# A change to a kernel

A Trainium2 kernel in Tile. Each change is traced through the code before it is run; then its result is given, and at the end why.

## The inputs

From the reference program:

~~~python
D_MODEL = 1024
BATCH = 1
SEQ = 512
DEPTH = 2
GRID_W = 64
Q_BLOCK = 128
ROPE_THETA = 10000.0
EPS = 1e-6
GQA_HEADS = 8
GQA_KV_HEADS = 2
GQA_GROUP = GQA_HEADS // GQA_KV_HEADS
GQA_HEAD_DIM = 64
GQA_WIDTH = GQA_HEADS * GQA_HEAD_DIM
GQA_KV_WIDTH = GQA_KV_HEADS * GQA_HEAD_DIM
MLA_HEADS = 8
MLA_Q_RANK = 256
MLA_KV_RANK = 128
MLA_NOPE_DIM = 64
MLA_ROPE_DIM = 32
MLA_V_DIM = 64
MLA_QK_DIM = MLA_NOPE_DIM + MLA_ROPE_DIM
MLA_WIDTH = MLA_HEADS * MLA_V_DIM
MIX_WIDTH = GQA_WIDTH + MLA_WIDTH
IN_SIZES = (GQA_WIDTH, GQA_KV_WIDTH, GQA_KV_WIDTH, MLA_Q_RANK, MLA_KV_RANK + MLA_ROPE_DIM)
IN_WIDTH = sum(IN_SIZES)
IN_OFFSETS = tuple(int(v) for v in np.cumsum(IN_SIZES)[:-1])
MEM_TOKENS = 256
MEM_HEADS = 4
MEM_HEAD_DIM = 128
MEM_WIDTH = MEM_HEADS * MEM_HEAD_DIM
N_EXPERTS = 16
EXPERT_FF = 512
EC_CAPACITY_FACTOR = 2
kernel_name = "hybrid_gqa_mla_memxattn_ecmoe_encoder"
_drawn_inputs = setup_inputs
def setup_inputs(seed: int = 0) -> dict:
    key = jax.random.key(seed)
    ks = iter(jax.random.split(key, 32))
    L = DEPTH
    def w(shape, fan_in):
        return jax.random.normal(next(ks), shape, jnp.float32) * fan_in ** -0.5
    def gain(shape):
        return 1.0 + 0.02 * jax.random.normal(next(ks), shape, jnp.float32)
    return {
        "x": jax.random.normal(next(ks), (BATCH, SEQ, D_MODEL), jnp.float32),
        "mem": jax.random.normal(next(ks), (BATCH, MEM_TOKENS, D_MODEL), jnp.float32),
        "ln_mix": gain((L, D_MODEL)),
        "w_in": w((L, D_MODEL, IN_WIDTH), D_MODEL),
        "gqa_q_norm": gain((L, GQA_HEAD_DIM)),
        "gqa_k_norm": gain((L, GQA_HEAD_DIM)),
        "mla_q_norm": gain((L, MLA_Q_RANK)),
        "mla_kv_norm": gain((L, MLA_KV_RANK)),
        "w_q_b": w((L, MLA_Q_RANK, MLA_HEADS * MLA_QK_DIM), MLA_Q_RANK),
        "w_kv_b": w((L, MLA_KV_RANK, MLA_HEADS * (MLA_NOPE_DIM + MLA_V_DIM)), MLA_KV_RANK),
        "out_norm_gqa": gain((L, GQA_WIDTH)),
        "out_norm_mla": gain((L, MLA_WIDTH)),
        "w_o": w((L, MIX_WIDTH, D_MODEL), MIX_WIDTH),
        "ln_mem": gain((L, D_MODEL)),
        "ln_mem_kv": gain((L, D_MODEL)),
        "w_mem_q": w((L, D_MODEL, MEM_WIDTH), D_MODEL),
        "w_mem_kv": w((L, D_MODEL, 2 * MEM_WIDTH), D_MODEL),
        "w_mem_o": w((L, MEM_WIDTH, D_MODEL), MEM_WIDTH),
        "ln_ffn": gain((L, D_MODEL)),
        "w_router": w((L, D_MODEL, N_EXPERTS), D_MODEL),
        "w_gate": w((L, N_EXPERTS, D_MODEL, EXPERT_FF), D_MODEL),
        "w_up": w((L, N_EXPERTS, D_MODEL, EXPERT_FF), D_MODEL),
        "w_down": w((L, N_EXPERTS, EXPERT_FF, D_MODEL), EXPERT_FF),
        "ln_final": gain((D_MODEL,)),
    }
def setup_inputs(seed=0):
    import zlib
    import numpy as np
    out = dict(_drawn_inputs(seed))
    spreads = {}
    factors = {'gqa_q_norm': 4.102,
     'gqa_k_norm': 3.811,
     'mla_q_norm': 3.646,
     'out_norm_gqa': 3.047,
     'out_norm_mla': 3.247,
     'ln_mem': 8.0,
     'ln_mem_kv': 8.0,
     'ln_ffn': 3.802,
     'ln_final': 2.922}
    for name, (base, spread) in spreads.items():
        noise = np.random.default_rng([zlib.crc32(name.encode()), seed]).standard_normal(out[name].shape)
        drawn = base * np.exp(spread * noise) if base else spread * noise
        out[name] = __import__('jax').numpy.asarray(drawn.astype(out[name].dtype))
    for name, factor in factors.items():
        out[name] = (out[name] * factor).astype(out[name].dtype)
    return out
~~~

## The kernel

This version passes the check below. Parts that the changes do not touch are left out, as marked.

~~~python
from contextlib import ExitStack
import numpy as np
import concourse.bass as bass
import concourse.tile as tile
from concourse import mybir
from concourse._compat import with_exitstack
F32 = mybir.dt.float32
F32R = mybir.dt.float32r
AF = mybir.ActivationFunctionType
ALU = mybir.AluOpType
AX = mybir.AxisListType
PSUM = bass.MemoryType.PSUM
P = 128
D = 1024
S = 512
L = 2
NB = S // P
ND = D // P
EPS = 1e-6
NE = 16
CAP = 64
FF = 512
EW_KEEP = 2
EW_A = 20
EW_B = 8
P_BUFS = 5
B4 = 12
LA = 4
@with_exitstack
def kernel_body(ctx: ExitStack, tc: tile.TileContext, a: dict, out: bass.AP):
    nc = tc.nc
    const = ctx.enter_context(tc.tile_pool(name="const", bufs=1))
    ew = ctx.enter_context(tc.tile_pool(name="ew", bufs=EW_KEEP))
    ps = ctx.enter_context(tc.tile_pool(name="ps", bufs=8, space=PSUM))
    uid = [0]
    def nm(s):
        uid[0] += 1
        return f"{s}_{uid[0]}"
    def bank():
        return ps.tile([P, 512], F32, tag="ps", name=nm("ps"))
    x = const.tile([P, NB, D], F32, name="x")
    ident = const.tile([P, P], F32, name="ident")
    nc.sync.dma_start(ident, a["ident"])
    gains = const.tile([P, L, 43], F32, name="gains")
# ... lines 45 to 47 left out
    mhalf = const.tile([P, 16], F32, name="mhalf")
    nc.gpsimd.memset(mhalf, -0.5)
    ones = const.tile([P, 1], F32, name="ones")
    nc.gpsimd.memset(ones, 1.0)
    qkg = const.tile([P, L, 128], F32, name="qkg")
    rope_m = const.tile([P, 2, NB, 32], F32, name="rope_m")
    wr = const.tile([P, L, ND, NE], F32, name="wr")
    iota = const.tile([P, CAP], F32, name="iota")
    ident_r = const.tile([P, P], F32R, name="ident_r")
    def late_constants():
        nc.sync.dma_start(qkg, a["qkg"])
        nc.sync.dma_start(rope_m, a["rope_m"])
        nc.sync.dma_start(wr, a["wr"])
        nc.sync.dma_start(iota, a["iota"])
        nc.vector.tensor_copy(ident_r, ident)
    G_MIX, G_MEM, G_MKV, G_FFN, G_CQ, G_CKV, G_OG, G_OM = 0, 8, 16, 24, 32, 34, 35, 39
    def gain(l, base, i):
        return gains[:, l, base + i:base + i + 1]
    def rstd(pool, ss, n, width, tag="rs", eps=EPS):
        v = pool.tile([P, n], F32, tag=tag + "v", name=nm("var"), bufs=2)
        nc.vector.tensor_scalar(v, ss, 1.0 / width, eps, op0=ALU.mult, op1=ALU.add)
        r = pool.tile([P, n], F32, tag=tag, name=nm("rstd"), bufs=2)
        nc.gpsimd.tensor_tensor(out=r, in0=v, in1=mhalf[:, :n], op=ALU.pow)
        return r
    def split(dst_hi, dst_lo, src, scale=1.0):
        if isinstance(scale, float) and scale == 1.0:
            nc.scalar.copy(dst_hi, src)
            nc.vector.tensor_tensor(out=dst_lo, in0=src, in1=dst_hi.bitcast(F32), op=ALU.subtract)
        else:
            nc.scalar.activation(dst_hi, src, AF.Copy, scale=scale)
            nc.vector.scalar_tensor_tensor(out=dst_lo, in0=src, scalar=scale, in1=dst_hi.bitcast(F32),
                                           op0=ALU.mult, op1=ALU.subtract)
    class Weights:
        def __init__(self, pool, chunks):
            self.pool, self.chunks, self.made, self.i = pool, chunks, [], 0
        def make(self, ahead):
            while len(self.made) < min(self.i + ahead, len(self.chunks)):
                src, nk, n = self.chunks[len(self.made)]
                raw = self.pool.tile([P, 2, 512], F32, tag="raw", name=nm("raw"), bufs=3)
                hi = self.pool.tile([P, 2, 512], F32R, tag="whi", name=nm("whi"), bufs=2)
                lo = self.pool.tile([P, 2, 512], F32R, tag="wlo", name=nm("wlo"), bufs=2)
                nc.sync.dma_start(raw[:, :nk, :n], src)
                split(hi[:, :nk, :n], lo[:, :nk, :n], raw[:, :nk, :n])
                self.made.append((hi, lo))
        def get(self):
            self.make(2)
            self.i += 1
            return self.made[self.i - 1]
    def mm3(o, lh, ll, rh, rl, start, stop):
        nc.tensor.matmul(o, lh, rh, start=start, stop=False)
        nc.tensor.matmul(o, ll, rh, start=False, stop=False)
        nc.tensor.matmul(o, lh, rl, start=False, stop=stop)
    def square_sum(ss, src, n, scale=1.0):
        j = const.tile([P, 512], mybir.dt.bfloat16, tag="junk", name=nm("junk"), bufs=1)
        nc.scalar.activation(j[:, :n], src, AF.Square, scale=scale, accum_out=ss)
    class Norm:
        def __init__(self, src):
            self.src = src
            self.ss = const.tile([P, NB, 2], F32, tag="nss", name=nm("nss"), bufs=3)
            self.v = const.tile([P, NB], F32, tag="nv", name=nm("nv"), bufs=3)
            self.r = const.tile([P, NB], F32, tag="nr", name=nm("nr"), bufs=3)
        def half(self, b, n):
            square_sum(self.ss[:, b, n:n + 1], self.src(b)[:, n * 512:(n + 1) * 512], 512)
        def rstd(self, b):
            ss, v = self.ss[:, b, :], self.v[:, b:b + 1]
            nc.vector.tensor_scalar(v, ss[:, 0:1], 1.0 / D, EPS, op0=ALU.mult, op1=ALU.add)
            nc.vector.scalar_tensor_tensor(out=v, in0=ss[:, 1:2], scalar=1.0 / D, in1=v, op0=ALU.mult, op1=ALU.add)
            nc.gpsimd.tensor_tensor(out=self.r[:, b:b + 1], in0=v, in1=mhalf[:, :1], op=ALU.pow)
            return self.r[:, b:b + 1]
        def apply(self, b, dst):
            nc.vector.tensor_scalar(dst, self.src(b), self.rstd(b), None, op0=ALU.mult)
    def x_norm():
        return Norm(lambda b: x[:, b, :])
    def softmax_exp(pool, s, n, groups=1, scale=None):
        m = pool.tile([P, groups], F32, tag="smm", name=nm("smm"), bufs=6)
        nc.vector.tensor_reduce(out=m, in_=s.rearrange("p (g n) -> p g n", g=groups), axis=AX.X, op=ALU.max, negate=True)
        if scale is not None:
            nc.vector.tensor_scalar(m, m, scale, None, op0=ALU.mult)
        p = pool.tile([P, 512], F32, tag="P", name=nm("P"), bufs=P_BUFS)
        z = pool.tile([P, groups], F32, tag="smz", name=nm("smz"), bufs=6)
        for g in range(groups):
            nc.scalar.activation(p[:, g * n:(g + 1) * n], s[:, g * n:(g + 1) * n], AF.Exp,
                                 bias=m[:, g:g + 1], scale=1.0 if scale is None else scale,
                                 accum_out=z[:, g:g + 1])
        return p, z
    def softmax_div(pool, p, z, n, groups=1):
        rz = pool.tile([P, groups], F32, tag="smr", name=nm("smr"), bufs=6)
        nc.vector.reciprocal(out=rz, in_=z)
        for g in range(groups):
            pg = p[:, g * n:(g + 1) * n]
            nc.vector.tensor_scalar(pg, pg, rz[:, g:g + 1], None, op0=ALU.mult)
    ks2 = [[2 * i, 2 * i + 1] for i in range(4)]
    for l in range(L):
        core_s, mix_s = ExitStack(), ExitStack()
        cp = core_s.enter_context(tc.tile_pool(name=f"core{l}", bufs=1, reuse_waits="tile"))
        ap = mix_s.enter_context(tc.tile_pool(name=f"mix{l}", bufs=1, reuse_waits="tile"))
        def b4(shape, dt, n):
            return cp.tile(shape, dt, tag="b4", name=nm(n), bufs=B4)
        chunks = []
        for w, n in (("w_in_a", 384), ("w_in_b", 384), ("w_in_c", 416)):
            chunks += [(a[w][l, i], 2, n) for i in range(4)]
        chunks += [(a["w_q_b"][l, g], 2, 384) for g in range(2)]
        for g in range(2):
            chunks += [(a["w_o"][l, g, n, i], 2, 512) for n in range(2) for i in range(2)]
        for w in ("w_mem_k", "w_mem_v", "w_mem_q"):
            chunks += [(a[w][l, i], 2, 512) for i in range(4)]
        chunks += [(a["w_mem_o"][l, n, i], 2, 512) for n in range(2) for i in range(2)]
        W = Weights(cp, chunks)
        def gemm_tok(his, los, ks, n, mid=(), post=()):
            acc = [bank() for _ in range(NB)]
            nk = sum(len(k) for k in ks)
            for ci, kk in enumerate(ks):
                if ci in mid:
                    mid[ci]()
                wh, wl = W.get()
                for b in range(NB):
                    bs = slice(b * P, (b + 1) * P)
                    for j, k in enumerate(kk):
                        mm3(acc[b][:, :n], his[k][:, bs], los[k][:, bs], wh[:, j, :n], wl[:, j, :n], k == 0, k == nk - 1)
                if ci in post:
                    post[ci]()
            return acc
        def transposed(xn, nblk, base, kper):
            his, los = [], []
            for d in range(ND):
                if d % kper == 0:
                    th = b4([P, kper, nblk * P], F32R, "hTh")
                    tl = b4([P, kper, nblk * P], F32R, "hTl")
                pt = bank()
                for b in range(nblk):
                    nc.tensor.transpose(pt[:, b * P:(b + 1) * P], xn(b)[:, d * P:(d + 1) * P], ident)
                split(th[:, d % kper, :], tl[:, d % kper, :], pt[:, :nblk * P], gain(l, base, d))
                his.append(th[:, d % kper, :])
                los.append(tl[:, d % kper, :])
            return his, los
        def x_transposed(base):
            return transposed(lambda b: x[:, b, :], NB, base, 2)
        W.make(1)
        if l == 0:
            nc.sync.dma_start(x[:, :, 512:1024], xd[:, :, 512:1024])
        W.make(2)
        his, los = x_transposed(G_MIX)
        mix_norm, ev = x_norm(), ap.tile([P, NB], F32, tag="ev", name=nm("ev"))
        def mix_rstd():
            for b in range(NB):
                for n in range(2):
                    mix_norm.half(b, n)
                mix_norm.rstd(b)
            nc.vector.tensor_scalar(ev, mix_norm.v, EPS, None, op0=ALU.mult)
        tabs = {}
        def rope_tables():
            if l == 0:
                late_constants()
            rope_g = ap.tile([P, 2, NB, 64], F32, tag="rope", name=nm("rope_g"))
            nc.sync.dma_start(rope_g, a["rope_g"])
            for nme, goff, sc in (("q", 0, 0.125), ("k", 64, 1.0)):
                g1 = ap.tile([P, 64], F32, tag="g1" + nme, name=nm("g1"))
                nc.gpsimd.tensor_scalar(g1, qkg[:, l, goff:goff + 64], sc, None, op0=ALU.mult)
                tcos = ap.tile([P, NB, 64], F32, tag="tc" + nme, name=nm("tc"))
                tsin = ap.tile([P, NB, 64], F32, tag="ts" + nme, name=nm("ts"))
                nc.gpsimd.tensor_tensor(out=tcos, in0=rope_g[:, 0], in1=g1.unsqueeze(1).broadcast_to([P, NB, 64]),
                                        op=ALU.mult)
                for hf in range(2):
                    o = slice(hf * 32, hf * 32 + 32)
                    i = slice(32 - hf * 32, 64 - hf * 32)
                    nc.gpsimd.tensor_tensor(out=tsin[:, :, o], in0=rope_g[:, 1, :, o],
                                            in1=g1[:, i].unsqueeze(1).broadcast_to([P, NB, 32]), op=ALU.mult)
                tabs[nme] = (tcos, tsin)
        qk = ap.tile([P, NB, 768], F32, tag="u12", name=nm("qk"))
        vg = ap.tile([P, NB, 128], F32, tag="vg", name=nm("vg"))
        cq = ap.tile([P, NB, 416], F32, tag="cq", name=nm("cq"))
        def rope_heads(pt, b, dst, nh, tab):
            w = nh * 64
            j = ap.tile([P, 384], F32, tag="rsq", name=nm("rsq"))
            nc.scalar.square(j[:, :w], pt)
            ss = ap.tile([P, 8], F32, tag="rss", name=nm("rss"), bufs=2)
            nc.vector.tensor_reduce(out=ss[:, :nh], in_=j[:, :w].rearrange("p (h d) -> p h d", d=64), axis=AX.X,
                                    op=ALU.add)
            r = rstd(ap, ss[:, :nh], nh, 64, tag=f"rr{nh}", eps=ev[:, b:b + 1])
            tcos, tsin = tab
            pv = pt.rearrange("p (h d) -> p h d", d=64)
            t1 = ap.tile([P, 384], F32, tag="rt1", name=nm("rt1"), bufs=2)
            t1v = t1[:, :w].rearrange("p (h d) -> p h d", d=64)
            nc.vector.tensor_tensor(out=t1v, in0=pv, in1=tcos[:, b:b + 1, :].broadcast_to([P, nh, 64]), op=ALU.mult)
            t2 = ap.tile([P, 384], F32, tag="rt2", name=nm("rt2"), bufs=2)
            t2v = t2[:, :w].rearrange("p (h d) -> p h d", d=64)
            for hf in range(2):
                o = slice(hf * 32, hf * 32 + 32)
                i = slice(32 - hf * 32, 64 - hf * 32)
                nc.vector.tensor_tensor(out=t2v[:, :, o], in0=pv[:, :, i],
                                        in1=tsin[:, b:b + 1, o].broadcast_to([P, nh, 32]), op=ALU.mult)
            nc.gpsimd.tensor_tensor(out=t1[:, :w], in0=t1[:, :w], in1=t2[:, :w], op=ALU.add)
            for d in dst:
                nc.vector.tensor_tensor(out=d, in0=t1v, in1=r.unsqueeze(2).broadcast_to([P, nh, 64]), op=ALU.mult)
        def q_cols(b, h0, nh):
            return [qk[:, b, h0 * 64:(h0 + nh) * 64].rearrange("p (h d) -> p h d", d=64)]
        acc_a = gemm_tok(his, los, ks2, 384, post={0: lambda: (rope_tables(), mix_rstd())})
        acc_b = gemm_tok(his, los, ks2, 384, post={
            b: lambda b=b: rope_heads(acc_a[b][:, 0:384], b, q_cols(b, 0, 6), 6, tabs["q"]) for b in range(NB)})
        def evac_b(b):
            kc = qk[:, b, 512:768].rearrange("p (h r d) -> p h r d", h=2, r=2)
            rope_heads(acc_b[b][:, 128:256], b, [kc[:, :, r, :] for r in range(2)], 2, tabs["k"])
            rope_heads(acc_b[b][:, 0:128], b, q_cols(b, 6, 2), 2, tabs["q"])
            nc.scalar.activation(vg[:, b, :], acc_b[b][:, 256:384], AF.Copy, scale=mix_norm.r[:, b:b + 1])
        class Unit:
            pass
        def stage_a(u):
            u.p, u.z = softmax_exp(cp, u.pair.score(u.r, u.qb), S)
        def stage_a2(u):
            softmax_div(cp, u.p, u.z, S)
        def stage_b(u):
            if u.w % 4 == 0:
                u.pair.pt = [b4([P, NB, 256], F32, "PT") for _ in range(2)]
            u.pt = u.pair.pt
            pt = bank()
            for tb in range(NB):
                nc.tensor.transpose(pt[:, tb * P:(tb + 1) * P], u.p[:, tb * P:(tb + 1) * P], ident)
            qs = slice(u.qb % 2 * P, u.qb % 2 * P + P)
            nc.scalar.copy(u.pt[u.r][:, :, qs], pt.rearrange("p (t q) -> p t q", t=NB))
        def stage_c(u):
            if u.w % 4 != 3:
# ... lines 269 to 273 left out
            for tb in range(NB):
                for r in range(2):
                    nc.tensor.matmul(o[r * 64:r * 64 + 64, qs], u.pair.v(r, tb), u.pt[r][:, tb, :],
                                     start=tb == 0, stop=tb == NB - 1)
            if u.w == 7:
                u.pair.grp.add(o)
        class Group:
            def __init__(self, gbase, norm=None):
                self.gbase, self.norm, self.h, self.l, self.sq = gbase, norm, [], [], None
            def add(self, o):
                t = b4([P, 2, S], F32R, "oT")
                split(t[:, 0, :], t[:, 1, :], o, gain(l, self.gbase, len(self.h)))
                self.h.append(t[:, 0, :])
                self.l.append(t[:, 1, :])
                s2 = ap.tile([P, S], F32, tag="osq", name=nm("osq"), bufs=2)
                nc.scalar.square(s2, o)
                if self.sq is None:
                    self.sq = s2
                else:
                    nc.gpsimd.tensor_tensor(out=self.sq, in0=self.sq, in1=s2, op=ALU.add)
            def block(self, n, b):
                if b == 0:
                    self.w = [W.get() for _ in range(2)]
                acc = bank()
                bs = slice(b * P, (b + 1) * P)
                for k in range(4):
                    wh, wl = self.w[k // 2]
                    mm3(acc, self.h[k][:, bs], self.l[k][:, bs], wh[:, k % 2, :], wl[:, k % 2, :], k == 0, k == 3)
                if n == 0 and b == 0:
                    pss = bank()
# ... lines 304 to 307 left out
                xs = x[:, b, n * 512:(n + 1) * 512]
                nc.vector.scalar_tensor_tensor(out=xs, in0=acc, scalar=self.r[:, b:b + 1], in1=xs,
                                               op0=ALU.mult, op1=ALU.add)
                if self.norm is not None:
                    self.norm.half(b, n)
            def pieces(self):
                return [lambda n=n, b=b: self.block(n, b) for n in range(2) for b in range(NB)]
        class Pair:
            pass
# ... lines 317 to 321 left out
        def prep_kk():
            kk = ap.tile([P, 2, 2, S], F32R, tag="k8", name=nm("kk"), bufs=2)
            st["kk"] = kk
            for h in range(2):
                pk = bank()
                for b in range(NB):
                    nc.tensor.transpose(pk[:, b * P:(b + 1) * P], qk[:, b, 512 + h * P:512 + h * P + P], ident)
                split(kk[:, h, 0, :], kk[:, h, 1, :], pk)
        def prep_q(hp):
            pq = bank()
            for b in range(NB):
                nc.tensor.transpose(pq[:, b * P:(b + 1) * P], qk[:, b, hp * P:(hp + 1) * P], ident)
            t = ap.tile([P, 2, S], F32R, tag="qm4", name=nm("qs"), bufs=4)
            for r in range(2):
                split(t[r * 64:r * 64 + 64, r, :], t[64 - r * 64:128 - r * 64, r, :], pq[r * 64:r * 64 + 64, :])
            st["q", hp] = t
        def pair_g(hp):
            pr = Pair()
            t, kk, kvh = st["q", hp], st["kk"], hp // 2
            def score(r, qb):
                s = bank()
                for i in range(2):
                    nc.tensor.matmul(s, t[:, r, qb * P:(qb + 1) * P], kk[:, kvh, i, :], start=i == 0, stop=i == 1)
                return s
            pr.score, pr.v, pr.grp = score, (lambda r, tb: vg[:, tb, kvh * 64:kvh * 64 + 64]), grp_g
            return pr
        def kr_rows():
            km = ap.tile([P, 2, 2, S], F32R, tag="k8", name=nm("km"), bufs=2)
            pt = bank()
            for b in range(NB):
                nc.tensor.transpose(pt[:96, b * P:(b + 1) * P], cq[:, b, 320:416], ident)
            for i in range(2):
                split(km[64:96, i, 0, :], km[64:96, i, 1, :], pt[64:96, :])
            st.setdefault("km", []).append(km)
        def mla_t():
            st["cqh"], st["cql"] = [], []
            for d in range(2):
                pt = bank()
                for b in range(NB):
                    nc.tensor.transpose(pt[:, b * P:(b + 1) * P], cq[:, b, d * P:(d + 1) * P], ident)
                t = b4([P, 2, S], F32R, "cqT")
                split(t[:, 0, :], t[:, 1, :], pt, gain(l, G_CQ, d))
                st["cqh"].append(t[:, 0, :])
                st["cql"].append(t[:, 1, :])
            ckvT = b4([P, 2, S], F32R, "ckvT")
            pt = bank()
            for b in range(NB):
                nc.tensor.transpose(pt[:, b * P:(b + 1) * P], cq[:, b, 256:384], ident)
            split(ckvT[:, 0, :], ckvT[:, 1, :], pt, gain(l, G_CKV, 0))
            st["ckvT"] = ckvT
        def mla_q(g, b):
            if g == 0 and b == 0:
                st["qm"] = ap.tile([P, NB, 8, 96], F32, tag="u12", name=nm("qm"))
# ... lines 375 to 377 left out
            wh, wl = st["wq"]
            acc = bank()
            bs = slice(b * P, (b + 1) * P)
            for k in range(2):
                mm3(acc[:, :384], st["cqh"][k][:, bs], st["cql"][k][:, bs], wh[:, k, :384], wl[:, k, :384], k == 0, k == 1)
            av = acc[:, 0:384].rearrange("p (h d) -> p h d", d=96)
            dst = qm[:, b, g * 4:g * 4 + 4, :]
            rq = st["rq"][:, b:b + 1]
            nc.scalar.activation(dst[:, :, 0:64], av[:, :, 0:64], AF.Copy, scale=rq)
            t1 = ap.tile([P, 4, 32], F32, tag="mt1", name=nm("mt1"), bufs=2)
            t2 = ap.tile([P, 4, 32], F32, tag="mt2", name=nm("mt2"), bufs=2)
# ... lines 389 to 394 left out
        def mla_kv_load():
            st["kvraw"] = b4([P, 2, 512], F32, "kvraw")
            nc.sync.dma_start(st["kvraw"], a["w_kv_b"][l])
        def mla_kv():
            wkh = b4([P, 2, 512], F32R, "wk")
            wvh = b4([P, 2, 512], F32R, "wv")
            raw = st["kvraw"]
            split(wkh[:, 0, :], wkh[:, 1, :], raw[:, 0, :])
            split(wvh[:, 0, :], wvh[:, 1, :], raw[:, 1, :])
            st["wkh"], st["wvh"] = wkh, wvh
            st["vm"] = ap.tile([P, NB, 512], F32, tag="vm", name=nm("vm"))
        def mla_v(b):
            acc = bank()
            bs = slice(b * P, (b + 1) * P)
            ckvT, wvh, vm = st["ckvT"], st["wvh"], st["vm"]
            mm3(acc, ckvT[:, 0, bs], ckvT[:, 1, bs], wvh[:, 0, :], wvh[:, 1, :], True, True)
            nc.scalar.copy(vm[:, b, :], acc)
        def prep_mk(hp):
            km, wkh, ckvT = st["km"][hp % 2], st["wkh"], st["ckvT"]
            pk = bank()
            hs = slice(hp * P, hp * P + P)
            mm3(pk, wkh[:, 0, hs], wkh[:, 1, hs], ckvT[:, 0, :], ckvT[:, 1, :], True, True)
            for i in range(2):
                split(km[0:64, i, 0, :], km[0:64, i, 1, :], pk[i * 64:i * 64 + 64, :])
        def prep_mq(h):
            qm = st["qm"]
            pq = bank()
            for b in range(NB):
                nc.tensor.transpose(pq[:96, b * P:(b + 1) * P], qm[:, b, h, :], ident)
            t = ap.tile([P, 2, S], F32R, tag="qm4", name=nm("qmT"), bufs=4)
            split(t[:96, 0, :], t[:96, 1, :], pq[:96, :], msc)
            st["qm", h] = t
        def pair_m(hp):
            pr = Pair()
            ts = [st["qm", 2 * hp + r] for r in range(2)]
            km, vm = st["km"][hp % 2], st["vm"]
            def score(r, qb):
                s = bank()
                bs = slice(qb * P, (qb + 1) * P)
                mm3(s, ts[r][:96, 0, bs], ts[r][:96, 1, bs], km[:96, r, 0, :], km[:96, r, 1, :], True, True)
                return s
            pr.score, pr.grp = score, grp_m
            pr.v = lambda r, tb: vm[:, tb, (2 * hp + r) * 64:(2 * hp + r) * 64 + 64]
            return pr
        hooks = {}
        def at(i, f):
            hooks.setdefault(i, []).append(f)
        at(0, prep_kk)
        for hp in range(4):
            at(max(0, 8 * hp - 2), lambda hp=hp: prep_q(hp))
        at(8, mla_kv_load)
        at(14, mla_t)
        at(15, kr_rows)
        at(16, mla_kv)
        for i in range(4):
            at(17 + i, lambda i=i: mla_v(i))
        for i in range(8):
            at(23 + i, lambda i=i: mla_q(i // 4, i % 4))
        at(33, kr_rows)
        for hp in range(4):
            at(29 + 8 * hp if hp else 31, lambda hp=hp: prep_mk(hp))
            for r in range(2):
                at(30 + r + 8 * hp if hp else 31, lambda h=2 * hp + r: prep_mq(h))
        for i, f in enumerate(grp_g.pieces()):
            at(40 + 2 * i if i < 5 else 60 + 2 * i, f)
        mem_in = {}
        def mem_prelude():
            mn = [b4([P, D], F32, "mn") for _ in range(2)]
            norm = Norm(lambda b: mn[b])
            for b in range(2):
                nc.sync.dma_start(mn[b], a["mem"][:, b, :])
            for b in range(2):
                for n in range(2):
                    norm.half(b, n)
                norm.apply(b, mn[b])
            mem_in["n"] = mn
        class Stream:
            def __init__(self, makers, hooks):
                self.makers, self.hooks, self.units, self.t = makers, hooks, [], 0
                self.n = 8 * len(makers)
            def step(self):
                t, n, units = self.t, self.n, self.units
                self.t += 1
                for f in self.hooks.get(t, ()):
                    f()
                if t < n:
                    if t % 8 == 0:
                        self.cur = self.makers[t // 8]()
                    u = Unit()
                    u.pair, u.w = self.cur, t % 8
                    u.r, u.qb = u.w % 2, u.w // 2
                    units.append(u)
                    stage_a(u)
                if 0 <= t - 1 < n:
                    stage_a2(units[t - 1])
                if 0 <= t - LA < n:
                    stage_b(units[t - LA])
                if 0 <= t - LA - 1 < n:
                    stage_c(units[t - LA - 1])
            def finish(self):
                last = max(self.n + LA, max(self.hooks))
                while self.t <= last:
                    self.step()
        stream = Stream([lambda hp=hp: pair_g(hp) for hp in range(4)] + [lambda hp=hp: pair_m(hp) for hp in range(4)],
                        hooks)
        acc = gemm_tok(his, los, ks2, 416, mid={3: stream.step},
                       post={0: lambda: (evac_b(0), evac_b(1)), 1: lambda: (evac_b(2), evac_b(3))})
        css = ap.tile([P, 2, NB], F32, tag="css", name=nm("css"))
        for b in range(NB):
            r = mix_norm.r[:, b:b + 1]
            nc.scalar.activation(cq[:, b, :], acc[b][:, 0:416], AF.Copy, scale=r)
        def mla_sums(b):
            for i, sl in enumerate((slice(0, 256), slice(256, 384))):
                j = ap.tile([P, 256], F32, tag="cjunk", name=nm("cjunk"))
                c = cq[:, b, sl]
                nc.vector.scalar_tensor_tensor(out=j[:, :c.shape[-1]], in0=c, scalar=1.0, in1=c, op0=ALU.mult,
                                               op1=ALU.mult, accum_out=css[:, i, b:b + 1])
        def mla_norm():
            st["rq"] = rstd(ap, css[:, 0, :], NB, 256, tag="rcq")
            rkv = rstd(ap, css[:, 1, :], NB, 128, tag="rckv")
            kt1 = ap.tile([P, NB, 32], F32, tag="kt1", name=nm("kt1"))
            kt2 = ap.tile([P, NB, 32], F32, tag="kt2", name=nm("kt2"))
            kr = cq[:, :, 384:416]
            nc.gpsimd.tensor_tensor(out=kt1, in0=kr, in1=rope_m[:, 0], op=ALU.mult)
            nc.gpsimd.tensor_tensor(out=kt2[:, :, 0:16], in0=kr[:, :, 16:32], in1=rope_m[:, 1, :, 0:16], op=ALU.mult)
            nc.gpsimd.tensor_tensor(out=kt2[:, :, 16:32], in0=kr[:, :, 0:16], in1=rope_m[:, 1, :, 16:32], op=ALU.mult)
            nc.gpsimd.tensor_tensor(out=kr, in0=kt1, in1=kt2, op=ALU.add)
            for b in range(NB):
                nc.vector.tensor_scalar(cq[:, b, 256:384], cq[:, b, 256:384], rkv[:, b:b + 1], None, op0=ALU.mult)
        for b in range(NB):
            hooks.setdefault(4 + b, []).append(lambda b=b: mla_sums(b))
        hooks[8].append(mla_norm)
        at(62, mem_prelude)
        stream.finish()
        for f in grp_m.pieces():
            f()
        mix_s.close()
        mn = mem_in["n"]
        mh, ml = transposed(lambda b: mn[b], 2, G_MKV, 4)
        kT = b4([P, 4, 256], F32, "kT")
        vv = b4([P, 2, 512], F32, "vv")
        acc = [bank() for _ in range(4)]
        for i in range(4):
            wh, wl = W.get()
            for h in range(4):
                for j in range(2):
                    k = 2 * i + j
                    hs = slice(h * P, (h + 1) * P)
                    mm3(acc[h][:, :256], wh[:, j, hs], wl[:, j, hs], mh[k], ml[k], k == 0, k == 7)
        for h in range(4):
            nc.scalar.copy(kT[:, h, :], acc[h][:, :256])
        acc = [bank() for _ in range(2)]
        for i in range(4):
            wh, wl = W.get()
            for m in range(2):
                for j in range(2):
                    k = 2 * i + j
                    ms = slice(m * P, (m + 1) * P)
                    mm3(acc[m], mh[k][:, ms], ml[k][:, ms], wh[:, j, :], wl[:, j, :], k == 0, k == 7)
        for m in range(2):
            nc.scalar.copy(vv[:, m, :], acc[m])
        his, los = x_transposed(G_MEM)
        for b in range(NB):
            mem_norm.rstd(b)
        acc = [bank() for _ in range(4)]
        for i in range(4):
            wh, wl = W.get()
            for h in range(4):
                for j in range(2):
                    k = 2 * i + j
                    hs = slice(h * P, (h + 1) * P)
                    mm3(acc[h], wh[:, j, hs], wl[:, j, hs], his[k], los[k], k == 0, k == 7)
        qT = []
        for h in range(4):
            if h % 2 == 0:
                t = b4([P, 2, S], F32, "qT")
            nc.scalar.activation(t[:, h % 2, :], acc[h], AF.Copy, scale=float(128 ** -0.5))
            qT.append(t[:, h % 2, :])
        oh, ol = [], []
        units = [(hp, qb) for hp in range(2) for qb in range(NB)]
        probs = {}
        pts = {}
        la = 4
        for i in range(len(units) + la):
            if i < len(units):
                hp, qb = units[i]
                s = bank()
                bs = slice(qb * P, (qb + 1) * P)
                for r in range(2):
                    nc.tensor.matmul(s[:, r * 256:r * 256 + 256], qT[2 * hp + r][:, bs], kT[:, 2 * hp + r, :],
                                     start=True, stop=True)
                probs[i] = softmax_exp(cp, s, 256, groups=2, scale=mem_norm.r[:, qb:qb + 1])
            if 0 <= i - 1 < len(units):
                softmax_div(cp, *probs[i - 1], 256, groups=2)
            if i - la < 0:
# ... lines 590 to 594 left out
            bs = slice(qb * P, (qb + 1) * P)
            pt = bank()
            for j in range(4):
                nc.tensor.transpose(pt[:, j * P:(j + 1) * P], p[:, j * P:(j + 1) * P], ident)
            nc.scalar.copy(pts[0][:, :, bs], pt[:, 0:256].rearrange("p (m q) -> p m q", m=2))
            nc.vector.tensor_copy(pts[1][:, :, bs], pt[:, 256:512].rearrange("p (m q) -> p m q", m=2))
            if qb == NB - 1:
                for r in range(2):
# ... lines 603 to 607 left out
                    split(t[:, 0, :], t[:, 1, :], o)
                    oh.append(t[:, 0, :])
                    ol.append(t[:, 1, :])
        ffn_norm = x_norm()
        wrg = cp.tile([P, ND, NE], F32, tag="wrg", name=nm("wrg"))
# ... lines 613 to 615 left out
        lg = const.tile([P, NB, NE], F32, tag="lg", name=nm("lg"))
        wo = {}
        def out_block(n, b):
            if b == 0:
                wo[n] = [W.get() for _ in range(2)]
            acc = bank()
            bs = slice(b * P, (b + 1) * P)
            for k in range(4):
                wh, wl = wo[n][k // 2]
                mm3(acc, oh[k][:, bs], ol[k][:, bs], wh[:, k % 2, :], wl[:, k % 2, :], k == 0, k == 3)
            xs = x[:, b, n * 512:(n + 1) * 512]
            nc.vector.tensor_tensor(out=xs, in0=acc, in1=xs, op=ALU.add)
            ffn_norm.half(b, n)
            if n == 1:
                ffn_norm.rstd(b)
        ht = {}
        def features(n, b):
            if n == 0:
                ht[b] = b4([P, ND, P], F32, "rht")
            pt = bank()
            for i in range(4):
                d = n * 4 + i
                nc.tensor.transpose(pt[:, i * P:(i + 1) * P], x[:, b, d * P:(d + 1) * P], ident)
            src = pt.rearrange("p (d t) -> p d t", d=4)
            nc.scalar.copy(ht[b][:, n * 4:n * 4 + 2, :], src[:, 0:2])
            nc.vector.tensor_copy(ht[b][:, n * 4 + 2:n * 4 + 4, :], src[:, 2:4])
        def logits(n, b):
            if n == 0:
                plg[b] = bank()
            for d in range(n * 4, n * 4 + 4):
                nc.tensor.matmul(plg[b][:, 0:NE], ht[b][:, d, :], wrg[:, d, :], start=d == 0, stop=d == ND - 1)
        def scaled(b):
            nc.vector.tensor_scalar(lg[:, b, :], plg[b][:, 0:NE], ffn_norm.r[:, b:b + 1], None, op0=ALU.mult)
        order = [(n, b) for n in range(2) for b in range(NB)]
        for i in range(len(order) + 3):
            if i < len(order):
                out_block(*order[i])
# ... lines 653 to 660 left out
        mp = moe.enter_context(tc.tile_pool(name=f"moe{l}", bufs=1, reuse_waits="tile"))
        ewa = moe.enter_context(tc.tile_pool(name=f"ewa{l}", bufs=EW_A, side="right", reuse_waits="tile"))
        xh = mp.tile([P, NB, D], F32R, name=nm("xh"))
        xl = mp.tile([P, NB, D], F32R, name=nm("xl"))
        aff = mp.tile([P, NB, NE], F32, name=nm("aff"))
        affr = mp.tile([P, NB, NE, 2], F32, name=nm("affr"))
        pos = mp.tile([P, 4, NB, 4], F32, name=nm("pos"))
        ewb = moe.enter_context(tc.tile_pool(name=f"ewb{l}", bufs=EW_B, reuse_waits="tile"))
        rsb = ffn_norm.r.unsqueeze(2).broadcast_to([P, NB, NE])
        mxl = mp.tile([P, NB], F32, name=nm("mxl"))
# ... lines 671 to 673 left out
        zl = mp.tile([P, NB], F32, name=nm("zl"))
        nc.vector.tensor_reduce(out=zl, in_=aff, axis=AX.X, op=ALU.add)
        rzl = mp.tile([P, NB], F32, name=nm("rzl"))
# ... lines 677 to 686 left out
        wk = mp.tile([NE, S], F32, tag="sg", name=nm("wk"))
        m8 = mp.tile([NE, CAP], F32, name=nm("m8"))
# ... lines 689 to 694 left out
        cs = mp.tile([NE, S], F32, tag="hT", name=nm("cs"))
# ... lines 696 to 705 left out
        def chunk(e, c):
            pool, tag, bufs = slots.pop(0)
            t = pool.tile([P, 1024], F32, tag=tag, name=nm("ew"), bufs=bufs)
            nc.sync.dma_start(t, a["moe"][l, e, c])
            return t
        class Experts:
            pass
        def gather(g):
            oh = mp.tile([P, NB, 256], F32R, tag="oh", name=nm("oh"), bufs=1)
# ... lines 715 to 719 left out
            for i, e in enumerate(prs):
                e.p = 2 * g + i
                e.xg = mp.tile([P, ND, P], F32, tag="xg", name=nm("xg"), bufs=3)
            def fill(d):
                pg = bank()
                for b in range(NB):
                    nc.tensor.matmul(pg[:, :256], xh[:, b, d * P:(d + 1) * P], oh[:, b, :], start=b == 0, stop=False)
                    nc.tensor.matmul(pg[:, :256], xl[:, b, d * P:(d + 1) * P], oh[:, b, :], start=False,
                                     stop=b == NB - 1)
                for i, e in enumerate(prs):
                    nc.scalar.activation(e.xg[:, d, :], pg[:, i * P:i * P + P], AF.Copy, scale=gain(l, G_FFN, d))
            for i, e in enumerate(prs):
                e.oh = oh[:, :, i * P:i * P + P]
                e.fill = [lambda d=d: fill(d) for d in range(ND)] if i == 0 else []
            return prs
        def select(e):
# ... lines 736 to 739 left out
            e.sel = mp.tile([P, S], F32R, tag="sel", name=nm("sel"), bufs=2)
# ... lines 741 to 746 left out
            e.gt = mp.tile([P, 2], F32, tag="gt", name=nm("gt"), bufs=2)
            nc.vector.tensor_copy(e.gt[0:64, :], pgt[0:64, 0:2])
            nc.vector.tensor_copy(e.gt[64:128, :], pgt[64:128, 2:4])
        def up_half(e, acc, w, kc):
            for j in range(4):
                k = kc * 4 + j
                if j % 2 == 0:
                    ch = [chunk(2 * e.p + i, w * 4 + k // 2) for i in range(2)]
                while e.fill and len(e.fill) > ND - 3 - k:
                    e.fill.pop(0)()
                for i in range(2):
                    nc.tensor.matmul(acc[i * 64:i * 64 + 64, :], e.xg[:, k, i * 64:i * 64 + 64],
                                     ch[i][:, j % 2 * 512:j % 2 * 512 + 512], start=k == 0, stop=k == 7)
        def hid_t(e):
            pH = bank()
            for f in range(4):
                nc.tensor.transpose(pH[:, f * P:(f + 1) * P], e.hid[:, f * P:(f + 1) * P], ident)
            e.hT = mp.tile([P, 4, P], F32, tag="hT", name=nm("hT"), bufs=1)
            nc.scalar.copy(e.hT, pH.rearrange("p (f s) -> p f s", f=4))
        def down(e):
# ... lines 767 to 774 left out
            for n in range(2):
                t = mp.tile([P, 2, 512], F32R, tag="y", name=nm("y"), bufs=2)
                split(t[:, 0, :], t[:, 1, :], py[n])
                e.y.append((t[:, 0, :], t[:, 1, :]))
        def scatter(e):
            for n in range(2):
                ns = slice(n * 512, n * 512 + 512)
                for b in range(NB):
                    o = bank()
                    sl = e.sel[:, b * P:(b + 1) * P]
                    for i in range(2):
                        nc.tensor.matmul(o, sl, e.y[n][i], start=i == 0, stop=i == 1)
                    nc.vector.tensor_tensor(out=x[:, b, ns], in0=o, in1=x[:, b, ns], op=ALU.add)
                    if l == L - 1 and e.p == NE // 2 - 1:
                        last_norm.half(b, n)
        last_norm = x_norm()
        prev = None
        for g in range(4):
            for e in gather(g):
# ... lines 794 to 806 left out
                sg = mp.tile([P, FF], F32, tag="sg", name=nm("sg"), bufs=1)
                nc.scalar.activation(sg, ag, AF.Silu, scale=e.gt[:, 1:2])
                nc.vector.scalar_tensor_tensor(out=sg, in0=au, scalar=e.gt[:, 0:1], in1=sg, op0=ALU.mult, op1=ALU.mult)
                e.hid = sg
# ... lines 811 to 815 left out
    fp = ctx.enter_context(tc.tile_pool(name="fin", bufs=1))
    lnf = fp.tile([P, D], F32, name="lnf")
    nc.sync.dma_start(lnf, a["lnf"])
    for b in range(NB):
        r = last_norm.rstd(b)
        o = fp.tile([P, D], F32, tag="fo", name=nm("fo"), bufs=4)
        nc.vector.scalar_tensor_tensor(out=o, in0=x[:, b, :], scalar=r, in1=lnf, op0=ALU.mult, op1=ALU.mult)
        nc.sync.dma_start(out[b * P:(b + 1) * P, :], o)
def _rope_tables(rot):
    axis = rot // 2
    row = np.repeat(np.arange(S // 64, dtype=np.float32), 64)
    col = np.tile(np.arange(64, dtype=np.float32), S // 64)
    inv = np.float32(10000.0) ** (-np.arange(0, axis, 2, dtype=np.float32) / np.float32(axis))
    ang = np.concatenate([row[:, None] * inv[None, :], col[:, None] * inv[None, :]], axis=-1).astype(np.float32)
    c, s = np.cos(ang), np.sin(ang)
    t = np.stack([np.concatenate([c, c], -1), np.concatenate([-s, s], -1)])
    return np.ascontiguousarray(t.reshape(2, NB, P, rot).transpose(2, 0, 1, 3)).astype(np.float32)
def _layout(i):
    def kchunk(w, nk):
        l, k, n = w.shape
        return np.ascontiguousarray(w.reshape(l, k // (P * nk), nk, P, n).transpose(0, 1, 3, 2, 4))
    def cols(g):
        return g.reshape(L, -1, P)
    a = {}
    a["x"] = np.ascontiguousarray(i["x"].reshape(S, D))
    a["mem"] = np.ascontiguousarray(i["mem"].reshape(2, P, D).transpose(1, 0, 2))
    g = np.concatenate([cols(i[n]) for n in ("ln_mix", "ln_mem", "ln_mem_kv", "ln_ffn", "mla_q_norm", "mla_kv_norm",
                                             "out_norm_gqa", "out_norm_mla")], axis=1)
    a["gains"] = np.ascontiguousarray(g.transpose(2, 0, 1))
    qk = np.concatenate([i["gqa_q_norm"], i["gqa_k_norm"]], axis=1)
    a["qkg"] = np.ascontiguousarray(np.broadcast_to(qk[None], (P, L, 128)))
    a["lnf"] = np.ascontiguousarray(np.broadcast_to(i["ln_final"][None], (P, D)))
    a["wr"] = np.ascontiguousarray(i["w_router"].reshape(L, ND, P, NE).transpose(2, 0, 1, 3))
    a["rope_g"] = _rope_tables(64)
    a["rope_m"] = _rope_tables(32)
    a["iota"] = np.ascontiguousarray(np.broadcast_to(np.arange(1, CAP + 1, dtype=np.float32)[None], (P, CAP)))
    a["ident"] = np.eye(P, dtype=np.float32)
    w = i["w_in"]
    a["w_in_a"] = kchunk(w[:, :, 0:384], 2)
    a["w_in_b"] = kchunk(w[:, :, 384:768], 2)
    a["w_in_c"] = kchunk(w[:, :, 768:1184], 2)
    a["w_q_b"] = np.concatenate([kchunk(i["w_q_b"][:, :, g * 384:g * 384 + 384], 2) for g in range(2)], axis=1)
    kv = i["w_kv_b"].reshape(L, P, 8, 2, 64)
    a["w_kv_b"] = np.ascontiguousarray(kv.transpose(0, 1, 3, 2, 4).reshape(L, P, 2, 512))
    wo = i["w_o"].reshape(L, 2, 2, 2, P, 2, 512)
    a["w_o"] = np.ascontiguousarray(wo.transpose(0, 1, 5, 2, 4, 3, 6))
    a["w_mem_q"] = kchunk(i["w_mem_q"], 2)
    a["w_mem_k"] = kchunk(i["w_mem_kv"][:, :, 0:512], 2)
    a["w_mem_v"] = kchunk(i["w_mem_kv"][:, :, 512:1024], 2)
    wm = i["w_mem_o"].reshape(L, 2, 2, P, 2, 512)
    a["w_mem_o"] = np.ascontiguousarray(wm.transpose(0, 4, 1, 3, 2, 5))
    moe = np.empty((L, NE, 12, P, 1024), np.float32)
    for n, name in enumerate(("w_gate", "w_up")):
        m = i[name].reshape(L, NE, 4, 2, P, FF).transpose(0, 1, 2, 4, 3, 5)
        moe[:, :, 4 * n:4 * n + 4] = m.reshape(L, NE, 4, P, 1024)
# ... lines 871 to 873 left out
def kernel(**inputs):
    import concourse.bacc as bacc
    from concourse.bass_utils import run_bass_kernel_spmd
    arrays = _layout({k: np.asarray(v) for k, v in inputs.items()})
    nc = bacc.Bacc("TRN2", target_bir_lowering=False, num_devices=1)
    aps = {k: nc.dram_tensor(k, v.shape, mybir.dt.from_np(v.dtype), kind="ExternalInput").ap()
           for k, v in arrays.items()}
    out = nc.dram_tensor("out", (S, D), F32, kind="ExternalOutput").ap()
    with tile.TileContext(nc) as tc:
        kernel_body(tc, aps, out)
    r = run_bass_kernel_spmd(nc, [arrays], core_ids=[0])
    return r.results[0]["out"].reshape(1, S, D)
~~~

## The check

Each version is built for the chip and then run in the instruction-level simulator with its race detector on. The run must end, and the outputs must be finite and agree with the reference within bounds. A version can fail by a data race, a semaphore race, a deadlock, NaN or inf, wrong values, a read of memory that it has not written, or a refusal by the build. The simulator fills memory that was never written with NaN and refuses most reads of bytes that still belong to an earlier tile. Tile gives a tile its slot at its first write; tiles of one tag take their slots in the order in which the code first writes them, while other ready work may be reordered; a deadlock over slots is found when the kernel is built.

## Change 1, to the kernel above

~~~diff
--- before.py
+++ after.py
@@ -26,6 +26,7 @@
 P_BUFS = 5
 B4 = 12
 LA = 4
+EARLY = [(1, 3), (2, 1), (2, 3), (3, 0), (3, 1), (3, 2)]
 @with_exitstack
 def kernel_body(ctx: ExitStack, tc: tile.TileContext, a: dict, out: bass.AP):
     nc = tc.nc
@@ -153,19 +154,17 @@
             chunks += [(a[w][l, i], 2, 512) for i in range(4)]
         chunks += [(a["w_mem_o"][l, n, i], 2, 512) for n in range(2) for i in range(2)]
         W = Weights(cp, chunks)
-        def gemm_tok(his, los, ks, n, mid=(), post=()):
+        def gemm_tok(his, los, ks, n, post=()):
             acc = [bank() for _ in range(NB)]
             nk = sum(len(k) for k in ks)
             for ci, kk in enumerate(ks):
-                if ci in mid:
-                    mid[ci]()
                 wh, wl = W.get()
                 for b in range(NB):
                     bs = slice(b * P, (b + 1) * P)
                     for j, k in enumerate(kk):
                         mm3(acc[b][:, :n], his[k][:, bs], los[k][:, bs], wh[:, j, :n], wl[:, j, :n], k == 0, k == nk - 1)
-                if ci in post:
-                    post[ci]()
+                    if (ci, b) in post:
+                        post[ci, b]()
             return acc
         def transposed(xn, nblk, base, kper):
             his, los = [], []
@@ -218,6 +217,7 @@
         cq = ap.tile([P, NB, 416], F32, tag="cq", name=nm("cq"))
         def rope_heads(pt, b, dst, nh, tab):
             w = nh * 64
+            pt = pt[:, :w]
             j = ap.tile([P, 384], F32, tag="rsq", name=nm("rsq"))
             nc.scalar.square(j[:, :w], pt)
             ss = ap.tile([P, 8], F32, tag="rss", name=nm("rss"), bufs=2)
@@ -241,14 +241,15 @@
                 nc.vector.tensor_tensor(out=d, in0=t1v, in1=r.unsqueeze(2).broadcast_to([P, nh, 64]), op=ALU.mult)
         def q_cols(b, h0, nh):
             return [qk[:, b, h0 * 64:(h0 + nh) * 64].rearrange("p (h d) -> p h d", d=64)]
-        acc_a = gemm_tok(his, los, ks2, 384, post={0: lambda: (rope_tables(), mix_rstd())})
-        acc_b = gemm_tok(his, los, ks2, 384, post={
-            b: lambda b=b: rope_heads(acc_a[b][:, 0:384], b, q_cols(b, 0, 6), 6, tabs["q"]) for b in range(NB)})
+        acc_a = gemm_tok(his, los, ks2, 384, post={(0, 3): lambda: (rope_tables(), mix_rstd())})
+        def evac_a(b):
+            kc = qk[:, b, 512:768].rearrange("p (h r d) -> p h r d", h=2, r=2)
+            rope_heads(acc_a[b][:, 0:128], b, [kc[:, :, r, :] for r in range(2)], 2, tabs["k"])
+            rope_heads(acc_a[b][:, 256:384], b, q_cols(b, 0, 2), 2, tabs["q"])
+            nc.scalar.activation(vg[:, b, :], acc_a[b][:, 128:256], AF.Copy, scale=mix_norm.r[:, b:b + 1])
+        acc_b = gemm_tok(his, los, ks2, 384, post={(0, b): lambda b=b: evac_a(b) for b in range(NB)})
         def evac_b(b):
-            kc = qk[:, b, 512:768].rearrange("p (h r d) -> p h r d", h=2, r=2)
-            rope_heads(acc_b[b][:, 128:256], b, [kc[:, :, r, :] for r in range(2)], 2, tabs["k"])
-            rope_heads(acc_b[b][:, 0:128], b, q_cols(b, 6, 2), 2, tabs["q"])
-            nc.scalar.activation(vg[:, b, :], acc_b[b][:, 256:384], AF.Copy, scale=mix_norm.r[:, b:b + 1])
+            rope_heads(acc_b[b], b, q_cols(b, 2, 6), 6, tabs["q"])
         class Unit:
             pass
         def stage_a(u):
@@ -497,8 +498,10 @@
                     self.step()
         stream = Stream([lambda hp=hp: pair_g(hp) for hp in range(4)] + [lambda hp=hp: pair_m(hp) for hp in range(4)],
                         hooks)
-        acc = gemm_tok(his, los, ks2, 416, mid={3: stream.step},
-                       post={0: lambda: (evac_b(0), evac_b(1)), 1: lambda: (evac_b(2), evac_b(3))})
+        post = {(0, b): lambda b=b: evac_b(b) for b in range(NB)}
+        for cb in EARLY:
+            post[cb] = stream.step
+        acc = gemm_tok(his, los, ks2, 416, post=post)
         css = ap.tile([P, 2, NB], F32, tag="css", name=nm("css"))
         for b in range(NB):
             r = mix_norm.r[:, b:b + 1]
@@ -851,8 +854,8 @@
     a["iota"] = np.ascontiguousarray(np.broadcast_to(np.arange(1, CAP + 1, dtype=np.float32)[None], (P, CAP)))
     a["ident"] = np.eye(P, dtype=np.float32)
     w = i["w_in"]
-    a["w_in_a"] = kchunk(w[:, :, 0:384], 2)
-    a["w_in_b"] = kchunk(w[:, :, 384:768], 2)
+    a["w_in_a"] = kchunk(np.concatenate([w[:, :, 512:768], w[:, :, 0:128]], axis=2), 2)
+    a["w_in_b"] = kchunk(w[:, :, 128:512], 2)
     a["w_in_c"] = kchunk(w[:, :, 768:1184], 2)
     a["w_q_b"] = np.concatenate([kchunk(i["w_q_b"][:, :, g * 384:g * 384 + 384], 2) for g in range(2)], axis=1)
     kv = i["w_kv_b"].reshape(L, P, 8, 2, 64)
~~~

### Trace

1. The hunks in order.
   - H1: constant `EARLY`, six (chunk, block) pairs.
   - H2: `gemm_tok` drops `mid`; `post` is keyed by `(ci, b)` and fires after block b's matmuls.
   - H3: `rope_heads` slices `pt = pt[:, :w]`.
   - H4: `acc_a` now yields k, v and q heads 0-1 through `evac_a`; `acc_b` yields q heads 2-7. This touches `qk`, `vg`, `tabs` and the PSUM tag "ps".
   - H5: the third GEMM runs `evac_b(b)` at chunk 0 and `stream.step` at the six `EARLY` points, instead of one step before chunk 3. This touches the tags "ps", "P" and "b4", and the stream counter `t`.
   - H6: host columns of `w_in_a` and `w_in_b` are reordered.

2. H6 against H4: do the columns match? By `IN_SIZES`, q is 0:512, k is 512:640 and v is 640:768. The new `w_in_a` is `w[:, :, 512:768]` followed by `w[:, :, 0:128]`, so its 384 columns are k at 0:128, v at 128:256 and q heads 0-1 at 256:384. `evac_a` reads `acc_a[b][:, 0:128]` for k, `[:, 128:256]` for v and `[:, 256:384]` into `q_cols(b, 0, 2)`. `w_in_b` is 128:512, six heads, and `evac_b` writes `q_cols(b, 2, 6)`, which is `qk` columns 128:512. Every column of `qk` and `vg` has one producer. The chunk shapes stay (2, 384). Closed.

3. H3: `rope_heads(acc_b[b], ...)` passes a 512-column tile; with nh = 6, w = 384, and the slice leaves 384 columns for the square and the `(h d)` view. For the 128-column operands w = 128, so the slice is the whole operand. Closed.

4. H2 and H4, order of producers. `rope_tables` and `mix_rstd` are at key (0, 3) of the first GEMM, so `tabs` and `mix_norm.r` are written before the second GEMM's `evac_a(0)`. `evac_a(b)` runs at (0, b) after block b's chunk 0 matmuls and reads `acc_a[b]`, whose last matmul (k = 7) came in the first GEMM. `evac_b(b)` stands likewise to `acc_b[b]`. `post` keys for chunk 0 and those of `EARLY` (chunks 1 to 3) do not collide.

5. PSUM slots: can eight banks deadlock? During the second GEMM, `acc_a` and `acc_b` hold 4 + 4. The third GEMM's `acc[b]` is first written at (0, b) and takes banks that `evac_a` freed in the second GEMM. Then `evac_b(0..3)` free the four banks of `acc_b`. Early step 0 at (1, 3) needs two `pk`, one `pq` and one score bank; by then four are free, and each has its readers (`split`, `softmax_exp`) issued in the same step. Later early steps take a score bank and, at t = 4 and 5, a transpose bank. Both are released by readers that do not wait on the GEMM. The accumulating `acc` sits in other banks, and accumulation bits belong to a bank, so its open groups are not cleared. Closed.

6. Other slots used by early steps. Tag "P" has 5: `stage_a` at t = 0..4 writes five, `stage_b(units[0])` at t = 4 reads the first, and t = 5 then reuses it. Tag "b4" has 12: `x_transposed` fills four `hTh` and four `hTl`, last read in the third GEMM, and t = 4 makes two `PT`, at most 10 together. No further `b4` tile is first written inside the GEMM. `kk` and `qs` fit "k8" (2) and "qm4" (4). Closed.

7. Data read by early steps. t = 0 at (1, 3) runs `prep_kk` (`qk` columns 512:768, written by `evac_a`) and `prep_q(0)` (columns 0:128, also `evac_a`). Hooks at t = 1 to 5 registered so far: the `at` calls give 0, 6, 8, 14, 15, 16 and later, so none. `prep_q(1)` is at t = 6, after the GEMM. `stage_c` for unit 0 is called at t = 5; its body is partly left out, but its visible test is `u.w % 4 != 3`, and `vg` is complete by then anyway.

8. Hooks registered after the GEMM: does the moved counter overtake any? Each step does `t = self.t`, `self.t += 1`, `for f in self.hooks.get(t, ())`. Before the change only one step ran inside the GEMM, leaving `self.t` = 1. Now the trips are (1,3) t=0, (2,1) t=1, (2,3) t=2, (3,0) t=3, (3,1) t=4, (3,2) t=5, leaving `self.t` = 6. The registration follows the GEMM and is unchanged: `hooks.setdefault(4 + b, []).append(lambda b=b: mla_sums(b))`. It places `mla_sums(0)` at 4, `mla_sums(1)` at 5, `mla_sums(2)` at 6 and `mla_sums(3)` at 7. `stream.finish()` resumes at t = 6 and only counts upward, so entries 4 and 5 are never looked up again. `mla_sums(0)` and `mla_sums(1)` are never traced.

9. What those two calls wrote. `css` is a fresh [P, 2, NB] tile made after the GEMM, and its only writer is `accum_out=css[:, i, b:b + 1]` in `mla_sums`. Columns b = 2 and 3 are written; columns 0 and 1 of both rows are not. At t = 8 `hooks[8].append(mla_norm)` fires, and `rstd(ap, css[:, 0, :], NB, 256, tag="rcq")` reads all four columns through `nc.vector.tensor_scalar(v, ss, 1.0 / width, eps, ...)`. `css[:, 1, :]` follows the same way. No memset of `css` stands in the printed lines between its creation and this read. In layer 0 those bytes of pool `mix0` belong to a tile that never wrote them. The read is issued on every schedule.

10. What would follow if the read were let through: filler NaN passes the mult, add and pow into `st["rq"]` and `rkv`, then into `cq[:, b, 256:384]` for blocks 0 and 1 and on into the MLA branch. The NaN is a consequence; its cause is the unwritten read.

11. Remaining places. `mla_norm` at 8 and `mla_kv_load` at 8 still run, as do the hooks at 6 and 7. `cq` is copied from `acc` right after the GEMM, before t = 6. `mla_q` is partly left out, but the finding does not depend on it.

12. Weighing: columns, banks, P slots and b4 slots all close. One fault is certain: six early steps consume times 4 and 5 before `mla_sums(0)` and `mla_sums(1)` are hung there, so half of `css` is read without ever being written. It should be met in layer 0 at the first `rstd` of `mla_norm`. The forecast is a read of unwritten memory, with NaN as the nearest alternative label.

Verdict before the run: it reads memory that it has not written, or goes out of bounds (chance of passing: 2 in 100).

### Result

The version read memory that it had not written, or went out of bounds.

~~~text
RuntimeError: Attempt to read data for sbuf tensor css_203_878 (id: 187) accessed memory that's partially uninitialized
~~~

## Trying a fix

Steps 8 and 9 found it: the message's `css_203_878` is the `css` tile, and "partially uninitialized" matches its columns 0 and 1, unwritten. The message does not say what 203, 878 and id 187 count. All four `mla_sums` hooks need times from 6, before `mla_norm` at 8.

~~~diff
--- before.py
+++ after.py
@@ -526,5 +526,5 @@
                 nc.vector.tensor_scalar(cq[:, b, 256:384], cq[:, b, 256:384], rkv[:, b:b + 1], None, op0=ALU.mult)
         for b in range(NB):
-            hooks.setdefault(4 + b, []).append(lambda b=b: mla_sums(b))
+            hooks.setdefault(6 + b // 2, []).append(lambda b=b: mla_sums(b))
         hooks[8].append(mla_norm)
         at(62, mem_prelude)
~~~

`stream.finish()` resumes at 6, so blocks 0 and 1 run at 6 and blocks 2 and 3 at 7; `mla_norm` at 8 then reads eight written sums. `cq` is complete by then. Two calls now share the single `cjunk` slot per step, but Tile makes each write to it wait for the one before, and the calls take no bank. The remaining risk is a fault in the early steps or left-out lines that this read hid; the trace's slot counts make that small. Chance of passing: 91 in 100.

The patched version passed the check.

The run confirms that the four missing sums, two for each of blocks 0 and 1, are now computed before the read; the patched version was not run on a chip. It cures the fault and keeps all six early steps. The sums of two blocks now share a step, instead of one block per step. The code also leaves room to move `mla_norm` later, as long as it stays before `mla_t` at 14.

## Why change 1 failed

The deciding rule is the code's: `step` looks up one time and only counts up, so a hook hung at a time already passed is never run. The earlier kernel took one step inside the GEMM, `mid={3: stream.step}`, and resumed at t = 1, which protected time 4. A chip would be harmed: the sums of squares of 256 tokens are never computed (not run).

The trace in hindsight. The forecast was right. Steps 8 and 9 decided it, and they hold: one recounts the early trips, the other names the reader and the missing columns. Step 7 leaned partly on the left-out body of `stage_c`; step 11 touched `mla_q`, also partly left out.

The bank and slot closures of steps 5 and 6 are supported by the patched version, which keeps the same `EARLY` points. The 203 in `css_203_878` is the count that `nm` gives, far too low for layer 1, so the tile is that of layer 0. The first `rstd` stays likely, as the message does not name the reader.

To carry over. When a change runs a hook-driven stream further before all its hooks are registered, compare the counter it leaves behind with every time registered afterwards. A hook at a passed time vanishes silently, so check who else writes its output.
